# A change to a kernel

A Trainium2 kernel in raw Bass. Each change is traced through the code before it is run; then its result is given, and at the end why.

## The inputs

From the reference program:

~~~python
D_MODEL = 1024
BATCH = 1
SEQ = 256
DEPTH = 2
GRID_W = 64
CTX_LEN = 256
RET_HEADS = 4
RET_DK = 128
RET_DV = 256
RET_CHUNK = 128
RET_GAMMA_EXP0 = 5
NA_HEADS = 8
NA_DH = 64
NA_KH_MAX = 8
NA_KW = 16
FOU_GROUPS = 4
FOU_DG = 128
N_BRANCH = 3
D_FF = 2816
ROPE_BASE = 10000.0
LN_EPS = 1e-6
RET_QK_W = RET_HEADS * RET_DK
RET_V_W = RET_HEADS * RET_DV
NA_W = NA_HEADS * NA_DH
FOU_W = FOU_GROUPS * FOU_DG
SPLIT_SIZES = (RET_QK_W, RET_QK_W, RET_V_W, RET_V_W, NA_W, NA_W, NA_W, FOU_W, N_BRANCH * D_MODEL)
SPLIT_POINTS = tuple(sum(SPLIT_SIZES[:i + 1]) for i in range(len(SPLIT_SIZES) - 1))
D_IN = sum(SPLIT_SIZES)
DEEPNORM_ALPHA = (2 * DEPTH) ** 0.25
DEEPNORM_BETA = (8 * DEPTH) ** -0.25
kernel_name = 'hybrid_retention_natten_fnet_prefix_trunk'
~~~

The reference program's inputs, by name, type and shape:

~~~text
x: float32 [1, 256, 1024]
c: float32 [1, 1024]
ctx: float32 [1, 256, 1024]
c_ctx: float32 [1024]
ada_w: float32 [2, 1024, 9216]
ada_b: float32 [2, 9216]
ln_w: float32 [2, 3, 1024]
ln_b: float32 [2, 3, 1024]
ffa_w1: float32 [2, 1024, 2816]
ffa_w3: float32 [2, 1024, 2816]
ffa_w2: float32 [2, 2816, 1024]
mix_w_in: float32 [2, 1024, 8192]
ret_decay_logit: float32 [2, 2, 4]
ret_gn_w: float32 [2, 1024]
ret_gn_b: float32 [2, 1024]
ret_w_out: float32 [2, 1024, 1024]
na_rpb: float32 [2, 8, 15, 31]
na_w_out: float32 [2, 512, 1024]
fou_w_out: float32 [2, 512, 1024]
mix_w_o: float32 [2, 1024, 1024]
ffb_w1: float32 [2, 1024, 2816]
ffb_w3: float32 [2, 1024, 2816]
ffb_w2: float32 [2, 2816, 1024]
~~~

## The kernel

This version passes the check below. Parts that the changes do not touch are left out, as marked.

~~~python
import itertools
from contextlib import ExitStack
import concourse.bass as bass
from concourse import mybir
F32 = mybir.dt.float32
F32R = mybir.dt.float32r
ALU = mybir.AluOpType
ACT = mybir.ActivationFunctionType
AXX = mybir.AxisListType.X
P = 128
D = 1024
KD = D // P
SEQ = CTX = 256
TOK = SEQ + CTX
NT = TOK // P
LT = SEQ // P
DEPTH = 2
FF = 2816
KF = FF // P
GRID_W = 64
ROWS = SEQ // GRID_W
RH, DK, DV = 4, 128, 256
NH, DH = 8, 64
FG = 4
RPB_R, RPB_C = 15, 31
TAB = 128
EPS = 1e-6
ALPHA = float((2 * DEPTH) ** 0.25)
C_RQ, C_RK, C_RV, C_RG = 0, 512, 1024, 2048
C_NQ, C_NK, C_NV, C_FU, C_GT = 3072, 3584, 4096, 4608, 5120
RING = 4
TAIL = RING
UN = 1024
FFN_IT = KF // 2
SUBS = 3 * DEPTH
AR = 2
FFN_ADA = (2, 1, 1, 2, 1, 1, 0) * 3 + (0,)
N_FIRST = 2 * KD
N_FFN = FFN_IT * 4
def plan():
    at, u = {}, 0
    def put(name, n):
        nonlocal u
        at[name] = u
        u += n
    put("first", N_FIRST)
    for l in range(DEPTH):
        put(("w13", 3 * l), N_FFN)
        put(("w2", 3 * l), KF)
        put(("ret_in", l), 4 * 4)
        put(("rv", l), 8)
        put(("fu", l), 4)
        put(("na_in", l), 2 * 4)
        put(("nv", l), 4)
        put(("merge", l), 8 * 5)
        put(("wo", l), 8)
        put(("w13", 3 * l + 2), N_FFN)
        put(("w2", 3 * l + 2), KF)
    at["end"] = u
    return at
def trunk(nc, io, out):
    AT = plan()
    END = AT["end"]
    ctx = ExitStack()
    with ctx:
        def sem(name):
            return ctx.enter_context(nc.semaphore(name))
        def sb(name, shape, dt=F32, scope=ctx):
            return scope.enter_context(nc.sbuf_tensor(name, shape, dt))
        ps = ctx.enter_context(nc.psum_tensor("ps", [P, 8, 512], F32))
        x = sb("x_res", [P, NT, D])
        raw = sb("raw", [P, RING, UN])
# ... lines 73 to 93 left out
        c2 = sb("c2", [P, 2, KD])
# ... lines 95 to 101 left out
        def transition(scope):
            return (sb("lnw" + scope.tag, [P, D], scope=scope), sb("lnb" + scope.tag, [P, D], scope=scope),
                    sb("tA" + scope.tag, [P, 2, D], scope=scope), sb("tB" + scope.tag, [P, NT, D], scope=scope))
# ... lines 105 to 150 left out
        tab = nc.dram_tensor("rpb_table", [DEPTH, NH, RPB_R, TAB], F32).ap()
        loaded = [sem(f"loaded{i}") for i in range(RING)]
        w_rounded, w_split, unit_done = sem("w_rounded"), sem("w_split"), sem("unit_done")
        c_in, ident_in, const_in, pad_zero, pad_in, tab_in, dist_in, dft_in, adab_in = [
            sem(n) for n in ("c_in", "ident_in", "const_in", "pad_zero", "pad_in", "tab_in", "dist_in", "dft_in", "adab_in")]
        x_in, tables_set, c_sig, c_silu = [sem(n) for n in ("x_in", "tables_set", "c_sig", "c_silu")]
        lg_abs, lg_exp, lg_ready = sem("lg_abs"), sem("lg_exp"), sem("lg_ready")
        ada_loaded = [sem(f"ada_loaded{i}") for i in range(AR)]
        ada_step, adab_turned, adab_copied, adab_ready = [sem(n) for n in ("ada_step", "adab_turned", "adab_copied", "adab_ready")]
        gbias_in, first_mm, ada_mm, gate_ready, mods_ready = [sem(n) for n in ("gbias_in", "first_mm", "ada_mm", "gate_ready", "mods_ready")]
# ... lines 161 to 180 left out
        def tiles(i):
            return NT if i < SUBS - 2 else LT
        def htiles(i):
            return NT if i < SUBS - 1 else LT
        def post0(i):
            return sum(tiles(j) for j in range(i))
        def pre0(i):
            return sum(htiles(j) for j in range(i))
        def y0(i):
            return sum(tiles(j) - 1 for j in range(i))
        def width(i):
            return tiles(i) * P
        def mid(l):
            return TOK if l < DEPTH - 1 else SEQ
        ffns = [i for i in range(SUBS) if i % 3 != 1]
        def ff0(i):
            return KF * ffns.index(i)
        def stage0(i):
            return sum(KF if j % 3 != 1 else KD for j in range(i))
        IN_A = 28
        r_items = [[(h, s) for h in range(RH) for s in range(2 if l < DEPTH - 1 else 1)] for l in range(DEPTH)]
        n_items = [[(h, s, q) for h in range(NH) for s in range(2 if l < DEPTH - 1 else 1) for q in range(LT)]
                   for l in range(DEPTH)]
        f_items = [[(gr, s) for gr in range(FG) for s in range(2 if l < DEPTH - 1 else 1)] for l in range(DEPTH)]
        r0 = [0, len(r_items[0])]
        n0 = [0, len(n_items[0])]
        f0 = [0, len(f_items[0])]
        N_CONST = 10
        SCORE_BANKS = (0, 1, 6)
        def streams(i):
            return 2 if tiles(i) == NT else 1
        def early(l):
            return 2 // (len(r_items[l]) // RH)
        def key_n(item):
            return TOK if item[1] == 0 else CTX
        def chunks(i):
            return [(i, 2)] + ([(i + 1, 0), (i + 1, 1)] if i + 1 < SUBS else [])
        def ada0(i):
            return KD * sum(len(chunks(j)) for j in range(i))
        def gate_halves(i):
            return 2 * sum(streams(j) for j in range(i))
        def chunk_streams(s, w):
            return streams(s) if w == 2 else htiles(s) // LT
        def ada_sums(i):
            return gate_halves(i) + 2 * i
        MERGE_ADA = KD + 2
        ada_ops = list(itertools.accumulate((chunk_streams(s, w) for i in range(SUBS) for s, w in chunks(i) for _ in range(KD)),
                                            initial=0))
        def load_bias(queue, l, h):
            for r in range(ROWS):
                row = (l * NH + h) * RPB_R + 7 - r
                src = bass.AP(tab.tensor, offset=row * TAB, ap=[[1, GRID_W], [TAB, ROWS], [1, GRID_W]])
                part = (r % 2) * GRID_W
                queue.dma_start(bias[part:part + GRID_W, h % 2, r // 2, :].rearrange("p (r c) -> p r c", r=ROWS), src)\
                     .then_inc(bias_in[h % 2], 16)
        block = ctx.enter_context(nc.Block())
        @block.sync
        def _(sp):
            def unit(u, src):
                if u >= N_FIRST + RING:
                    sp.wait_ge(w_split, u - RING + 1)
                elif u >= RING:
                    sp.wait_ge(unit_done, u - RING + 1)
                s = u % RING
                k = src.shape[1]
                sp.dma_start(raw[:, s, :].rearrange("p (k n) -> p k n", k=k), src).then_inc(loaded[s], 16)
            def ada_load(i, n):
                s, w = chunks(i)[n // KD]
                kt, m = n % KD, ada0(i) + n
                if m >= AR:
                    sp.wait_ge(ada_step, ada_ops[m - AR + 1])
                sp.dma_start(araw[:, m % AR, :], io["ada_w"][s // 3, kt * P:(kt + 1) * P, bass.ds((s % 3 * 3 + w) * D, D)])\
                  .then_inc(ada_loaded[m % AR], 16)
            def gate_bias(i):
                if i:
                    sp.wait_ge(gate_ready, gate_halves(i))
                c = (i % 3 * 3 + 2) * D
                sp.dma_start(gbias[:], io["ada_b"][i // 3, c:c + D].partition_broadcast(P)).then_inc(gbias_in, 16)
            def rows(w, c0, n, k0=0, k1=KD):
                return w[k0 * P:k1 * P, bass.ds(c0, n)].rearrange("(k p) n -> p k n", p=P)
            sp.dma_start(c2[:, 0, :], io["c"].rearrange("a (k p) -> p (a k)", p=P), allow_slow_non_contiguous=True).then_inc(c_in, 16)
            sp.dma_start(c2[:, 1, :], io["c_ctx"].rearrange("(k p) -> p k", p=P), allow_slow_non_contiguous=True).then_inc(c_in, 16)
            for u in range(N_FIRST):
                unit(u, rows(io["ada_w"][0], u * P, P))
            def ln_params(i, T):
                lnw, lnb = T[0], T[1]
                if i % 3 == 1:
                    sp.wait_ge(unit_done, AT["wo", i // 3])
                elif i >= 1:
                    sp.wait_ge(ff_mul, 2 + ff0(i) + 1)
                sp.dma_start(lnw[:], io["ln_w"][i // 3, i % 3].partition_broadcast(P)).then_inc(ln_in, 16)
                sp.dma_start(lnb[:], io["ln_b"][i // 3, i % 3].partition_broadcast(P)).then_inc(ln_in, 16)
            def ffn(i):
                l, w = i // 3, "ffa" if i % 3 == 0 else "ffb"
                w1, w3, w2 = io[w + "_w1"][l], io[w + "_w3"][l], io[w + "_w2"][l]
                u = AT["w13", i]
                gate_bias(i)
                n_ada = KD * len(chunks(i))
                issued = 0
                for p in range(KF):
                    unit(u + 2 * p, rows(w1, p * P, P))
                    upto = min(n_ada, sum(FFN_ADA[:max(p - 4, 0)]) + AR)
                    for n in range(issued, upto):
                        ada_load(i, n)
                    issued = upto
                    unit(u + 2 * p + 1, rows(w3, p * P, P))
# ... lines 287 to 339 left out
            for t in range(LT):
                sp.wait_ge(x_ready, post0(SUBS - 1) + t + 1)
                sp.dma_start(out[0, t * P:(t + 1) * P, :], x[:, t, :]).then_inc(stored, 16)
            sp.wait_ge(stored, 16 * LT)
        @block.scalar
        def _(act):
            A = nc.scalar
            def rounded(u):
                if u >= END:
                    return
                s = u % RING
                act.wait_ge(loaded[s], 16 * (u // RING + 1))
                act.wait_ge(unit_done, u - RING + 1)
                A.activation(wh[:, s, :], raw[:, s, :], ACT.Copy).then_inc(w_rounded, 1)
            def norm(i, tB, u):
                def pre_scale(t):
                    act.wait_ge(pre_rstd, pre0(i) + t + 1)
                    A.activation(tB[:, t], x[:, t], ACT.Identity, scale=mv[:, 1, t, 2:3],
                                 bias=mv[:, 1, t, 3:4]).then_inc(pre_norm, 1)
                def modulate(t):
                    act.wait_ge(h_turned, pre0(i) + t + 1)
                    y = ps[:, 2 * t:2 * t + 2].rearrange("p a n -> p (a n)").rearrange("p (k n) -> p k n", k=KD)
                    s = t // LT
                    for k in range(KD):
                        ins = A.activation(tB[:, t, k * P:(k + 1) * P], y[:, k], ACT.Identity, scale=modT[:, i % 2, 1, k, s:s + 1],
                                           bias=modT[:, i % 2, 0, k, s:s + 1])
                    ins.then_inc(h_mod, 1)
                def round_h(t):
                    if t < NT - 1:
                        act.wait_ge(h_mod, (NT - 1) * i + t + 1)
                    else:
                        act.wait_ge(h_mod_last, i + 1)
                    A.activation(hh[:, :, t * P:(t + 1) * P], tB[:, t].rearrange("p (k n) -> p k n", k=KD),
                                 ACT.Copy).then_inc(h_hi, 1)
                n = htiles(i)
                if i == 0:
                    for t in range(n):
                        pre_scale(t)
                    for j in range(RING):
                        rounded(N_FIRST + j)
                else:
                    for t in range(LT):
                        pre_scale(t)
                        for j in range(2):
                            rounded(u + 2 * t + j)
                act.wait_ge(mods_ready, 2 * (i + 1))
                for t in range(LT):
                    modulate(t)
                    round_h(t)
                if i > 0:
                    for t in range(LT, n):
                        pre_scale(t)
                for t in range(LT, n):
                    if t < NT - 1:
                        modulate(t)
                    round_h(t)
            def form_b(i, u, src, n, ready, base, per):
                N = width(i)
                sh_ = (stage_m if i % 3 == 1 else stage_f)[0]
                for k0 in range(n):
                    if k0 >= TAIL:
                        rounded(u + RING + k0 - TAIL)
                    act.wait_ge(ready, base + per * (k0 + 1))
                    if k0 >= TAIL:
                        act.wait_ge(unit_done, u + k0 - TAIL + 1)
                    A.activation(sh_[:, k0 % TAIL, 0:N], src[:, k0, 0:N], ACT.Copy).then_inc(stage_hi, 1)
            def ffn(i):
                N = htiles(i) * P
                u, m = AT["w13", i], ff0(i)
                for p in range(KF):
                    v, j = u + 2 * p, p % 2
                    rounded(v + 4)
                    act.wait_ge(unit_done, v + 1)
                    act.wait_ge(ff_mul, m + p + 1)
                    A.activation(T_ffn[2][:, j, 0:N], ps[:, 2 * j, 0:N], ACT.Sigmoid).then_inc(ff_sig, 1)
                    rounded(v + 5)
                form_b(i, AT["w2", i], g, KF, ff_mul, 2 + m, 1)
            def decay(l, h):
                f, b = 2 * l * RH + h, (2 * l + 1) * RH + h
                act.wait_ge(dec_arg, RH * l + h + 1)
                if RH * l + h >= 1:
                    act.wait_ge(dec_ready, RH * l + h)
                A.activation(dec[:, h % 2, 0:2], dec[:, h % 2, 0:2], ACT.Exp)
                A.activation(dec2[:], dist[:, 2], ACT.Exp, scale=small[:, 5, f:f + 1])
                A.activation(dec[:, h % 2, 2:4], dist[:, 3], ACT.Exp, scale=small[:, 5, b:b + 1]).then_inc(dec_exp, 1)
            def retention(l):
                items, b = r_items[l], r0[l]
                per = len(items) // RH
                for h in range(1, early(l)):
                    decay(l, h)
                for t in range(len(items)):
                    act.wait_ge(r_out, b + t + 1)
                    if t >= 1:
                        act.wait_ge(r_var, b + t)
                    A.activation(rq2[:], ps[:, 4 + t % 3].rearrange("p (a n) -> p a n", a=2), ACT.Square).then_inc(r_sq, 1)
                    if t + 2 < len(items) and (t + 2) % per == 0 and (t + 2) // per >= early(l):
                        decay(l, (t + 2) // per)
# ... lines 437 to 460 left out
            def mixer(l):
                i, N = 3 * l + 1, mid(l)
                u = AT["ret_in", l]
                for j in range(16):
                    rounded(u + 4 + j)
                act.dma_start(dist[:], io["k_dist"]).then_inc(dist_in, 16)
                act.dma_start(dft_d[:], io["k_dft_d"]).then_inc(dft_in, 16)
                act.dma_start(dft_n[:], io["k_dft_n"]).then_inc(dft_in, 16)
                for p in range(4):
                    act.wait_ge(in_copied, 4 + IN_A * l + 2 * p + 2)
# ... lines 471 to 493 left out
                for t in range(NT):
                    act.wait_ge(*((nv_tile, (NT - 1) * l + t + 1) if t < NT - 1 else (unit_done, u + 4)))
                    A.copy(nv[:, t], ps[:, t]).then_inc(nv_copied, 1)
                attention(l, N)
# ... lines 498 to 500 left out
                def gate(v, mm, w):
                    act.wait_ge(unit_done, v + 2 * w + 1)
                    act.wait_ge(g_sum, 40 * l + 5 * mm + 2 * w + 1)
                    A.activation(sg[:, w, 0:N], ps[:, (0, 2, 5)[w], 0:N], ACT.Sigmoid).then_inc(g_sig, 1)
# ... lines 505 to 517 left out
            for t in range(LT):
                act.dma_start(x[:, t, :], io["x"][0, t * P:(t + 1) * P, :]).then_inc(x_in, 16)
                act.dma_start(x[:, LT + t, :], io["ctx"][0, t * P:(t + 1) * P, :]).then_inc(x_in, 16)
            act.wait_ge(c_in, 32)
            A.activation(c2s[:], c2[:], ACT.Sigmoid).then_inc(c_sig, 1)
            act.dma_start(ident[:], io["k_ident"]).then_inc(ident_in, 16)
            for l in range(DEPTH):
                act.dma_start(adarow[:, l, :], io["ada_b"][l].rearrange("(r c) -> r c", c=P)).then_inc(adab_in, 16)
            act.wait_ge(pad_zero, 1)
            for l in range(DEPTH):
                act.dma_start(pad[:, l, 48:48 + RPB_C], io["na_rpb"][l].rearrange("h r c -> (h r) c")).then_inc(pad_in, 16)
            norm(0, T_ffn[3], N_FIRST)
            for dst, name in ((flip, "k_flip"), (swap, "k_swap"), (ropeC, "k_rope_c"), (ropeS, "k_rope_s"), (wmask, "k_wmask")):
                act.dma_start(dst[:], io[name]).then_inc(const_in, 16)
            for l in range(DEPTH):
                act.dma_start(gnw[:, l, :], io["ret_gn_w"][l].rearrange("(k p) -> p k", p=P), allow_slow_non_contiguous=True).then_inc(const_in, 16)
                act.dma_start(gnb[:, l, :], io["ret_gn_b"][l].rearrange("(k p) -> p k", p=P), allow_slow_non_contiguous=True).then_inc(const_in, 16)
            act.dma_start(lgt[:], io["ret_decay_logit"].rearrange("l d h -> (l d h)").partition_broadcast(P)).then_inc(const_in, 16)
            act.wait_ge(pad_in, 16 * DEPTH)
            for l in range(DEPTH):
# ... lines 538 to 552 left out
        def _(pool):
            G = nc.gpsimd
            steps = [0]
            def link(ins):
                steps[0] += 1
                ins.then_inc(pool_step, 1)
                pool.wait_ge(pool_step, steps[0])
            def rstd(which, t, done):
                m = mv[:, which, t]
                link(G.tensor_scalar(m[:, 1:2], m[:, 1:2], EPS, None, ALU.add))
                ins = G.tensor_tensor(m[:, 2:3], m[:, 1:2], nhalf[:, 0:1], ALU.pow)
                if which == 0:
                    ins.then_inc(done, 1)
                    return
                link(ins)
                link(G.tensor_tensor(m[:, 3:4], m[:, 0:1], m[:, 2:3], ALU.mult))
                G.tensor_scalar(m[:, 3:4], m[:, 3:4], -1.0, None, ALU.mult).then_inc(done, 1)
            def norm(i, post, pre):
                npost, npre = tiles(i - 1) if post else 0, htiles(i) if pre else 0
                for t in range(max(npost, npre) + 1):
                    if t < npost:
                        pool.wait_ge(post_stat, post0(i - 1) + t + 1)
                        rstd(0, t, post_rstd)
                    if 1 <= t <= npre:
                        pool.wait_ge(pre_stat, pre0(i) + t)
                        rstd(1, t - 1, pre_rstd)
# ... lines 579 to 595 left out
        def _(dve):
            V = nc.vector
            steps = [0]
            def link(ins):
                steps[0] += 1
                ins.then_inc(dve_step, 1)
                dve.wait_ge(dve_step, steps[0])
            def f(ap):
                return ap.bitcast(F32)
            def split(u):
                if u >= END:
                    return
                dve.wait_ge(w_rounded, u + 1)
                s = u % RING
                V.tensor_tensor(wl[:, s, :], raw[:, s, :], f(wh[:, s, :]), ALU.subtract).then_inc(w_split, 1)
            def ada(i, n):
                s, w = chunks(i)[n // KD]
                kt, m = n % KD, ada0(i) + n
                dve.wait_ge(ada_loaded[m % AR], 16 * (m // AR + 1))
                for st in range(chunk_streams(s, w)):
                    c = c2[:, st, kt:kt + 1]
                    if kt == 0:
                        if m:
                            dve.wait_ge(ada_mm, ada_sums(i) + (0, gate_halves(i + 1) - gate_halves(i), gate_halves(i + 1) - gate_halves(i) + 1)[n // KD])
                        ins = V.tensor_scalar(acc[:, st], araw[:, m % AR], c, None, ALU.mult)
                    else:
                        dve.wait_ge(ada_step, ada_ops[m - 1] + st + 1)
                        ins = V.scalar_tensor_tensor(out=acc[:, st], in0=araw[:, m % AR], scalar=c, in1=acc[:, st], op0=ALU.mult, op1=ALU.add)
                    ins.then_inc(ada_step, 1)
            def take_gates(i, st, banks):
                dve.wait_ge(gbias_in, 16 * (i + 1))
                for h in range(2):
                    dve.wait_ge(ada_mm, ada_sums(i) + 2 * st + h + 1)
                    w = slice(h * 512, (h + 1) * 512)
                    V.scalar_tensor_tensor(out=gateB[:, st, w], in0=ps[:, banks[h], :], scalar=float(DV), in1=gbias[:, w], op0=ALU.mult,
                                           op1=ALU.add).then_inc(gate_ready, 1)
            def take_mods(s, w, bank, scale):
                ns = htiles(s) // LT
                c = s % 3 * 3 * KD + w * KD
                y = ps[:, bank, w * 2 * KD:(w + 1) * 2 * KD].rearrange("p (k s) -> p k s", k=KD)
                b = adaT[:, s // 3, c:c + KD].unsqueeze(2).broadcast_to([P, KD, ns])
                V.scalar_tensor_tensor(out=modT[:, s % 2, w, :, 0:ns], in0=y[:, :, 0:ns], scalar=scale, in1=b, op0=ALU.mult,
                                       op1=ALU.add).then_inc(mods_ready, 1)
            def next_mods(i, w, bank):
                dve.wait_ge(ada_mm, ada_sums(i + 1) - 1 + w)
                take_mods(i + 1, w, bank, float(DV))
            def norm(i, T, post, pre, y_done):
# ... lines 643 to 646 left out
                def stats(src, which, t, done):
                    for k in range(2):
                        ins = V.bn_stats(st[:, which, t % 2, 6 * k:6 * k + 6], src[:, k * 512:(k + 1) * 512])
                    link(ins)
                    V.bn_aggr(mv[:, which, t, 0:2], st[:, which, t % 2, 0:12]).then_inc(done, 1)
                def residual(t):
                    a = tA[:, t % 2]
                    if t < tiles(i - 1) - 1:
                        dve.wait_ge(y_tile, y0(i - 1) + t + 1)
                    else:
                        dve.wait_ge(unit_done, y_done)
                    dve.wait_ge(gate_ready, gate_halves(i))
                    link(V.scalar_tensor_tensor(out=a, in0=ps[:, 2 * t:2 * t + 2].rearrange("p a n -> p (a n)"),
                                                scalar=1.0 if (i - 1) % 3 == 1 else 0.5, in1=gateB[:, t // LT], op0=ALU.mult, op1=ALU.mult))
                    link(V.scalar_tensor_tensor(out=a, in0=x[:, t], scalar=ALPHA, in1=a, op0=ALU.mult, op1=ALU.add))
                    stats(a, 0, t, post_stat)
                def affine(t):
                    a = tA[:, t % 2]
                    dve.wait_ge(post_rstd, post0(i - 1) + t + 1)
                    link(V.scalar_tensor_tensor(out=a, in0=a, scalar=mv[:, 0, t, 0:1], in1=lnw[:], op0=ALU.subtract, op1=ALU.mult))
                    V.scalar_tensor_tensor(out=x[:, t], in0=a, scalar=mv[:, 0, t, 2:3], in1=lnb[:], op0=ALU.mult,
                                           op1=ALU.add).then_inc(x_ready, 1)
                    dve.wait_ge(x_ready, post0(i - 1) + t + 1)
                def rest(t):
                    dve.wait_ge(h_hi, pre0(i) + t + 1)
                    V.tensor_tensor(hl[:, :, t * P:(t + 1) * P], tB[:, t].rearrange("p (k n) -> p k n", k=KD),
                                    f(hh[:, :, t * P:(t + 1) * P]), ALU.subtract).then_inc(h_lo, 1)
                def modulate(t):
                    dve.wait_ge(h_turned, pre0(i) + t + 1)
                    dve.wait_ge(mods_ready, 2 * (i + 1))
                    y = ps[:, 2 * t:2 * t + 2].rearrange("p a n -> p (a n)").rearrange("p (k n) -> p k n", k=KD)
                    s = t // LT
                    for k in range(KD):
                        ins = V.tensor_scalar(tB[:, t, k * P:(k + 1) * P], y[:, k], modT[:, i % 2, 1, k, s:s + 1],
                                              modT[:, i % 2, 0, k, s:s + 1], ALU.mult, ALU.add)
                    ins.then_inc(h_mod_last, 1)
                def front(t):
                    if post:
                        affine(t)
                    if pre and t < npre:
                        stats(x[:, t], 1, t, pre_stat)
                if i == 0:
                    dve.wait_ge(x_in, 16 * NT)
                    for t in range(npre):
                        front(t)
                    dve.wait_ge(adab_turned, DEPTH)
                    V.tensor_copy(adaT[:].rearrange("p l r -> p (l r)"), ps[:, 6, 0:DEPTH * 72]).then_inc(adab_copied, 1)
                    dve.wait_ge(adab_copied, 1)
                    for l in range(DEPTH):
                        b = adaT[:, l].rearrange("p (s w k) -> p s w k", w=3, k=KD)[:, :, 1, :]
                        ins = V.tensor_scalar(b, b, 1.0, None, ALU.add)
                    link(ins)
                    for w in range(2):
                        dve.wait_ge(unit_done, (w + 1) * KD)
                        take_mods(0, w, 7 - 2 * w, 1.0)
                    for j in range(RING):
                        split(N_FIRST + j)
                    for t in range(LT):
                        rest(t)
                else:
                    u = y_done
                    residual(0)
                    residual(1)
                    front(0)
                    if npost > LT:
                        residual(2)
                    front(1)
                    if pre:
                        split(u)
                        split(u + 1)
                    if npost > LT:
                        residual(3)
                    if pre:
# ... lines 720 to 729 left out
            def form_b(i, u, src, n):
                N, b = width(i), stage0(i)
                sh_, sl_ = stage_m if i % 3 == 1 else stage_f
                for k0 in range(n):
                    if k0 >= TAIL:
                        split(u + RING + k0 - TAIL)
                    dve.wait_ge(stage_hi, b + k0 + 1)
                    V.tensor_tensor(sl_[:, k0 % TAIL, 0:N], src[:, k0, 0:N], f(sh_[:, k0 % TAIL, 0:N]), ALU.subtract).then_inc(stage_lo, 1)
            def ffn(i):
                N = htiles(i) * P
                u, m = AT["w13", i], ff0(i)
                n_ada, n = KD * len(chunks(i)), 0
                for p in range(KF):
# ... lines 743 to 748 left out
                    dve.wait_ge(ff_gate, m + p + 1)
                    dve.wait_ge(unit_done, v + 2)
                    V.tensor_tensor(g[:, p, 0:N], sgb, ps[:, 2 * j + 1, 0:N], ALU.mult).then_inc(ff_mul, 1)
                    if p == 7:
# ... lines 753 to 763 left out
            def rope(l, k):
                t = kq[:, k, 0:SEQ]
                dve.wait_ge(rope_mm, 8 * l + k + 1)
                V.tensor_tensor(rq2[:, k % 2], ps[:, 5 + k % 2, 0:SEQ], ropeS[:], ALU.mult)
                link(V.tensor_tensor(t, t, ropeC[:], ALU.mult))
                V.tensor_tensor(t, t, rq2[:, k % 2], ALU.add).then_inc(rope_done, 1)
            def dec_first(l, h):
                ff_, bb = 2 * l * RH + h, (2 * l + 1) * RH + h
                d = dec[:, h % 2, 0:2]
                link(V.tensor_scalar(d, dist[:, 0], small[:, 5, ff_:ff_ + 1], None, ALU.mult))
                V.scalar_tensor_tensor(out=d, in0=dist[:, 1], scalar=small[:, 5, bb:bb + 1], in1=d, op0=ALU.mult,
                                       op1=ALU.add).then_inc(dec_arg, 1)
            def decays(l):
                dve.wait_ge(dist_in, 16 * (l + 1))
                for h in range(early(l)):
                    dec_first(l, h)
# ... lines 780 to 795 left out
                def variance(t):
                    dve.wait_ge(r_var, b + t + 1)
                    V.tensor_scalar(rve[:, t % 2], ps[:, 7, SEQ:SEQ + LT], EPS, None, ALU.add).then_inc(r_vare, 1)
                def diagonal(t):
                    dve.wait_ge(r_rstd, b + t + 1)
                    for q in range(LT):
                        ins = V.tensor_scalar(rr[:, t % 2, q], ident[:], rve[:, t % 2, q:q + 1], float(DV), ALU.mult, ALU.mult)
                    ins.then_inc(r_diag, 1)
                def scale(t):
                    dve.wait_ge(r_spread, b + t + 1)
                    V.tensor_copy(rsp[:], ps[:, 7, 0:SEQ]).then_inc(r_taken, 1)
                    dve.wait_ge(r_taken, b + t + 1)
                    dve.wait_ge(r_sq, b + t + 1)
                    for a in range(2):
                        ins = V.tensor_tensor(ro[:, a], ps[:, 4 + t % 3, a * SEQ:(a + 1) * SEQ], rsp[:], ALU.mult)
                    ins.then_inc(r_used, 1)
                    dve.wait_ge(r_used, b + t + 1)
                def finish(t):
                    h, s = items[t]
                    for a in range(2):
                        k = 2 * h + a
                        ins = V.tensor_scalar(ro[:, a], ro[:, a], gnw[:, l, k:k + 1], gnb[:, l, k:k + 1], ALU.mult, ALU.add)
                    link(ins)
                    w = rgz[:, 2 * h:2 * h + 2, s * SEQ:(s + 1) * SEQ]
                    V.tensor_tensor(w, w, ro[:], ALU.mult).then_inc(r_fin, 1)
# ... lines 821 to 839 left out
                def invert(t):
                    dve.wait_ge(n_exp, b + t + 1)
                    if t >= 3:
                        dve.wait_ge(n_turn, b + t - 2)
                    link(V.reciprocal(nmax[:, t % 3, 3:4], nmax[:, t % 3, 2:3]))
                    V.tensor_scalar(jd[:, t % 3], flip[:] if items[t][1] == 0 else ident[:], nmax[:, t % 3, 3:4], None,
                                    ALU.mult).then_inc(n_jd, 1)
                def maximum(t):
                    h, s, q = items[t]
                    y = ps[:, SCORE_BANKS[t % 3]]
                    dve.wait_ge(n_score, b + t + 1)
                    if s == 0:
                        if q == 0:
                            dve.wait_ge(bias_masked, NH * l + h + 1)
                        link(V.tensor_tensor(y[:, 0:SEQ], y[:, 0:SEQ], bias[:, h % 2, q], ALU.add))
                    link(V.tensor_reduce(nmax[:, t % 3, 0:1], y[:, 0:key_n(items[t])], AXX, ALU.max))
                    V.tensor_scalar(nmax[:, t % 3, 1:2], nmax[:, t % 3, 0:1], -1.0, None, ALU.mult).then_inc(n_max, 1)
# ... lines 857 to 867 left out
            def copy_in(dst, u, idx):
                dve.wait_ge(unit_done, u + 1)
                V.tensor_copy(dst, ps[:, idx % 4, 0:dst.shape[-1]]).then_inc(in_copied, 1)
            def mixer(l):
# ... lines 872 to 890 left out
                for t in range(NT):
                    if t < NT - 1:
                        dve.wait_ge(rv_tile, (NT - 1) * l + t + 1)
                    else:
                        dve.wait_ge(unit_done, u + KD)
                    y = ps[:, 2 * t:2 * t + 2].rearrange("p a n -> p (a n)").rearrange("p (h n) -> p h n", h=RH)
                    m = vmean[:, t % 2]
                    link(V.tensor_reduce(m, y, AXX, ALU.add))
                    link(V.tensor_scalar(m, m, 1.0 / DV, None, ALU.mult))
                    V.tensor_tensor(rv[:, t].rearrange("p (h n) -> p h n", h=RH), y,
                                    m.unsqueeze(2).broadcast_to([P, RH, DV]), ALU.subtract).then_inc(rv_copied, 1)
                retention(l)
                for j in range(4):
# ... lines 904 to 921 left out
                for j in range(4):
                    split(u + 4 + j + 4)
                    dve.wait_ge(unit_done, u + 4 + j + 1)
                    d = nkq[:, 1, j]
                    ins = V.tensor_scalar(d[:, 0:SEQ].rearrange("p (r c) -> p r c", c=GRID_W)[:, :, ::-1],
# ... lines 927 to 942 left out
                for mm in range(KD):
                    v, q = u + 5 * mm, 5 + 40 * l + 5 * mm
                    z = rgz[:, mm, 0:N]
                    def gated(w, out, bank, uu):
                        dve.wait_ge(g_sig, 3 + 24 * l + 3 * mm + w + 1)
                        dve.wait_ge(unit_done, v + uu)
                        V.tensor_tensor(out, sg[:, w, 0:N], ps[:, bank, 0:N], ALU.mult).then_inc(g_sum, 1)
                    split(v + 4)
# ... lines 951 to 957 left out
                        gated(w, sg[:, w, 0:N], bank, 4)
                        dve.wait_ge(g_sum, q + 2 + 2 * n)
                        V.tensor_tensor(z, z, sg[:, w, 0:N], ALU.add).then_inc(g_sum, 1)
                        dve.wait_ge(g_sum, q + 3 + 2 * n)
                    if mm == 3:
                        next_mods(i, 0, 6)
                    if mm == 7:
                        next_mods(i, 1, 7)
                    else:
                        for n in range(2):
                            ada(i, MERGE_ADA + 2 * mm + n)
                form_b(i, AT["wo", l], rgz, KD)
            dve.sem_inc(ff_mul, 2)
            dve.sem_inc(in_copied, 4)
            dve.sem_inc(g_sum, 5)
            dve.sem_inc(w_split, N_FIRST)
            dve.wait_ge(c_sig, 1)
            V.tensor_tensor(c2[:], c2[:], c2s[:], ALU.mult).then_inc(c_silu, 1)
            norm(0, T_ffn, False, True, 0)
            dve.wait_ge(lg_exp, 1)
            link(V.tensor_scalar(small[:, 2], small[:, 1], 2.0, None, ALU.add))
            link(V.reciprocal(small[:, 3], small[:, 2]))
            link(V.tensor_tensor(small[:, 2], small[:, 1], small[:, 3], ALU.mult))
            link(V.tensor_tensor(small[:, 3], small[:, 2], small[:, 2], ALU.mult))
            link(V.tensor_scalar(small[:, 4], small[:, 3], 1.0 / 15, None, ALU.mult))
            for c in (13, 11, 9, 7, 5, 3):
                link(V.scalar_tensor_tensor(out=small[:, 4], in0=small[:, 4], scalar=1.0 / c, in1=small[:, 3],
                                            op0=ALU.add, op1=ALU.mult))
            link(V.tensor_scalar(small[:, 4], small[:, 4], 1.0, -2.0, ALU.add, ALU.mult))
            link(V.tensor_tensor(small[:, 4], small[:, 4], small[:, 2], ALU.mult))
            V.scalar_tensor_tensor(out=small[:, 5], in0=lgt[:], scalar=0.0, in1=small[:, 4], op0=ALU.min,
                                   op1=ALU.add).then_inc(lg_ready, 1)
            dve.wait_ge(lg_ready, 1)
            for l in range(DEPTH):
                ffn(3 * l)
                norm(3 * l + 1, T_ffn, True, True, AT["ret_in", l])
                mixer(l)
                norm(3 * l + 2, T_mix, True, True, AT["w13", 3 * l + 2])
                ffn(3 * l + 2)
                norm(3 * l + 3, T_ffn, True, 3 * l + 3 < SUBS, AT["w13", 3 * l + 3] if 3 * l + 3 < SUBS else END)
        @block.tensor
        def _(pe):
            T = nc.tensor
            def three(out, a, b, start, stop):
                T.matmul(out, a[0], b[0], start=start, stop=False)
                T.matmul(out, a[0], b[1], start=False, stop=False)
                return T.matmul(out, a[1], b[0], start=False, stop=stop)
            def ready(u):
                pe.wait_ge(w_split, u + 1)
            def form_a(u, bank, src, n, kts=KD, row=0, last=True, n0=0):
                s = u % RING
                if row == 0:
                    ready(u)
                for kt in range(kts):
                    c = (row + kt) * P
                    ins = three(ps[:, bank, n0:n], (wh[:, s, c:c + P], wl[:, s, c:c + P]),
                                (src[0][:, kt, n0:n], src[1][:, kt, n0:n]), kt == 0, kt == kts - 1)
                if last:
                    ins.then_inc(unit_done, 1)
            def first(u):
                s, w, k = u % RING, u // KD, u % KD
                pe.wait_ge(loaded[s], 16 * (u // RING + 1))
                c = 2 * (w * KD + k)
                for kt in range(KD):
                    ins = T.matmul(ps[:, 7 - 2 * w, c:c + 2], raw[:, s, kt * P:(kt + 1) * P], c2[:, :, kt], start=kt == 0, stop=kt == KD - 1)
                ins.then_inc(unit_done, 1)
            def ada_gates(i, st, banks):
                pe.wait_ge(ada_step, ada_ops[ada0(i) + KD])
                for h in range(2):
                    T.matmul(ps[:, banks[h], :], mean256[:], acc[:, st, h * 512:(h + 1) * 512], start=True, stop=True).then_inc(ada_mm, 1)
            def ada_mods(i, w, bank):
                pe.wait_ge(ada_step, ada_ops[ada0(i) + (w + 2) * KD])
                for k in range(KD):
                    for st in range(htiles(i + 1) // LT):
                        c = 2 * (w * KD + k) + st
                        ins = T.matmul(ps[:, bank, c:c + 1], acc[:, st, k * P:(k + 1) * P], mean256[:, 0:1], start=True, stop=True)
                ins.then_inc(ada_mm, 1)
            def turn(i, t):
                tB = (T_mix if i % 3 == 2 else T_ffn)[3]
                pe.wait_ge(pre_norm, pre0(i) + t + 1)
                for k in range(KD):
                    ins = T.transpose(ps[:, 2 * t + k // 4, (k % 4) * P:(k % 4 + 1) * P], tB[:, t, k * P:(k + 1) * P], ident[:])
                ins.then_inc(h_turned, 1)
            def begin(i, units):
                if i:
                    turn(i, 0)
                    turn(i, 1)
                pe.wait_ge(h_lo, pre0(i) + LT)
                if htiles(i) == LT:
                    for u, bank in units:
# ... lines 1048 to 1057 left out
            def form_b(i, u, n, made, count):
                b = stage0(i)
                sh_, sl_ = stage_m if i % 3 == 1 else stage_f
                def product(k0, t, first=False, last=False):
                    s = (u + k0) % RING
                    a = (sh_[:, k0 % TAIL, t * P:(t + 1) * P], sl_[:, k0 % TAIL, t * P:(t + 1) * P])
                    for h in range(2):
                        w = slice(h * 512, (h + 1) * 512)
                        ins = three(ps[:, 2 * t + h, :], a, (wh[:, s, w], wl[:, s, w]), first, last)
                    return ins
                def staged(k0):
                    pe.wait_ge(w_split, u + k0 + 1)
                    pe.wait_ge(stage_lo, b + k0 + 1)
                staged(0)
                late = (0, 1) if i % 3 != 1 else (2, 3)
                for t in [t for t in range(tiles(i)) if t not in late] + [t for t in range(tiles(i)) if t in late]:
                    if t == late[0]:
                        pe.wait_ge(made, count)
                    ins = product(0, t, first=True)
                ins.then_inc(unit_done, 1)
                for k0 in range(1, n - TAIL):
                    staged(k0)
                    for t in range(tiles(i)):
                        ins = product(k0, t)
                    ins.then_inc(unit_done, 1)
                for t in range(tiles(i)):
                    for k0 in range(n - TAIL, n):
# ... lines 1085 to 1087 left out
                        if t == tiles(i) - 1:
                            ins.then_inc(unit_done, 1)
                        elif k0 == n - 1:
                            ins.then_inc(y_tile, 1)
            def ffn(i):
# ... lines 1093 to 1095 left out
                for p in range(KF):
# ... lines 1097 to 1104 left out
                    if i + 1 < SUBS and p == 13:
                        pe.wait_ge(gate_ready, gate_halves(i + 1))
                        ada_mods(i, 0, 4)
                    if i + 1 < SUBS and p == 20:
                        ada_mods(i, 1, 5)
                pe.wait_ge(gate_ready, gate_halves(i + 1))
                if i + 1 < SUBS:
                    pe.wait_ge(mods_ready, 2 * (i + 2))
                form_b(i, AT["w2", i], KF, ff_mul, 2 + m + KF)
            def token_form(u, n, width_, tile_done, between={}):
                kt_per = UN // width_
                def product(k, t):
                    s = (u + k) % RING
                    for kk in range(kt_per):
                        kt = k * kt_per + kk
                        a = (hh[:, kt, t * P:(t + 1) * P], hl[:, kt, t * P:(t + 1) * P])
                        for h in range(width_ // 512):
                            w = slice(kk * 512 + h * 512, kk * 512 + (h + 1) * 512)
                            ins = three(ps[:, t * (width_ // 512) + h, :], a, (wh[:, s, w], wl[:, s, w]),
                                        kt == 0, kt == KD - 1)
                    return ins
                for k in range(n - TAIL):
                    ready(u + k)
                    for t in range(NT):
                        ins = product(k, t)
                    ins.then_inc(unit_done, 1)
                for t in range(NT):
                    for k in range(n - TAIL, n):
# ... lines 1133 to 1135 left out
                        if t == NT - 1:
                            ins.then_inc(unit_done, 1)
                        elif k == n - 1:
                            ins.then_inc(tile_done, 1)
# ... lines 1140 to 1143 left out
                def scores(t):
                    h, s = items[t]
                    if t >= 2:
                        pe.wait_ge(r_prob, b + t - 1)
                    for j, kt in enumerate(range(NT) if s == 0 else range(LT, NT)):
                        ins = T.matmul(ps[:, 2 * (t % 2) + j // 2, (j % 2) * SEQ:(j % 2 + 1) * SEQ],
                                       kq[:, h, kt * P:(kt + 1) * P], kq[:, 4 + h, s * SEQ:(s + 1) * SEQ],
                                       start=True, stop=True)
                    ins.then_inc(r_score, 1)
                def values(t):
                    h, s = items[t]
                    pe.wait_ge(r_prob, b + t + 1)
                    if t >= 3:
                        pe.wait_ge(r_used, b + t - 2)
                    kts = list(range(NT) if s == 0 else range(LT, NT))
                    for a in range(2):
                        for j, kt in enumerate(kts):
                            c = h * DV + a * P
                            ins = T.matmul(ps[:, 4 + t % 3, a * SEQ:(a + 1) * SEQ], rv[:, kt, c:c + P], rp[:, t % 2, j],
                                           start=j == 0, stop=j == len(kts) - 1)
                    ins.then_inc(r_out, 1)
                def variance(t):
                    pe.wait_ge(r_sq, b + t + 1)
                    if t >= 1:
                        pe.wait_ge(r_taken, b + t)
                    for q in range(LT):
                        for a in range(2):
                            ins = T.matmul(ps[:, 7, SEQ + q:SEQ + q + 1], rq2[:, a, q * P:(q + 1) * P], mean256[:, 0:1],
                                           start=a == 0, stop=a == 1)
                    ins.then_inc(r_var, 1)
                def spread(t):
                    pe.wait_ge(r_diag, b + t + 1)
                    T.matmul(ps[:, 7, 0:SEQ], mean256[:], rr[:, t % 2].rearrange("p q n -> p (q n)"), start=True, stop=True)\
                     .then_inc(r_spread, 1)
# ... lines 1178 to 1196 left out
                def scores(t):
                    h, s, q = items[t]
                    if t >= 3:
                        pe.wait_ge(n_exp, b + t - 2)
                    p0 = DH * (h % 2)
                    c = s * SEQ + q * P
                    T.matmul(ps[:, SCORE_BANKS[t % 3], 0:key_n(items[t])], nkq[p0:p0 + DH, 1, h // 2, c:c + P],
                             nkq[p0:p0 + DH, 0, h // 2, s * SEQ:TOK], start=True, stop=True).then_inc(n_score, 1)
                def turned(t):
                    pe.wait_ge(n_jd, b + t + 1)
                    if t >= 2:
                        pe.wait_ge(n_turnc, b + t - 1)
                    for j in range(key_n(items[t]) // P):
                        w = slice(j * P, (j + 1) * P)
                        ins = T.matmul(ps[:, 2 + t % 2, w], prob[:, t % 3, w], jd[:, t % 3], start=True, stop=True)
                    ins.then_inc(n_turn, 1)
                def values(t):
                    h, s, q = items[t]
                    pr = h // 2
                    pe.wait_ge(n_turnc, b + t + 1)
                    if t % (2 * per) == 0 and pr >= 2:
                        pe.wait_ge(n_lo, 4 * l + pr - 1)
                    p0, c = DH * (h % 2), s * SEQ + q * P
                    kts = list(range(NT) if s == 0 else range(LT, NT))
                    for j, kt in enumerate(kts):
                        ins = T.matmul(ps[p0:p0 + DH, 4 + pr % 2, c:c + P], nv[:, kt, h * DH:(h + 1) * DH],
                                       probT[:, t % 2, j * P:(j + 1) * P], start=j == 0, stop=j == len(kts) - 1)
                    ins.then_inc(n_out, 1)
# ... lines 1225 to 1231 left out
            def mixer(l):
                i, N, src = 3 * l + 1, mid(l), (hh, hl)
                c0 = IN_A * l + 1
                def inputs(u, idx, n, fresh=True):
                    for j in range(4):
                        if j or fresh:
                            pe.wait_ge(in_copied, c0 + idx + j)
                            form_a(u + j, j, src, n)
                        if KD < idx + j < 2 * KD:
                            rope(idx + j - KD - 1)
                def rope(k):
                    pe.wait_ge(in_copied, c0 + 3 + KD + k + 1)
                    if k >= 2:
                        pe.wait_ge(rope_done, 8 * l + k - 1)
                    T.matmul(ps[:, 5 + k % 2, 0:SEQ], swap[:], kq[:, k, 0:SEQ], start=True, stop=True).then_inc(rope_mm, 1)
# ... lines 1247 to 1294 left out
                pe.wait_ge(nv_copied, NT * (l + 1))
                pe.wait_ge(gate_ready, gate_halves(i + 1))
                attention(l)
                u = AT["merge", l]
# ... lines 1299 to 1314 left out
                        pe.wait_ge(n_lo, 4 * (l + 1))
                    form_a(v + 3, 3, (ah, al), N, kts=4, last=False)
                    form_a(v + 3, 4, (fh, fl), N, kts=4, row=4)
                    pe.wait_ge(g_sig, sgn + 3)
                    form_a(v + 4, 5, src, N)
                pe.wait_ge(mods_ready, 2 * (i + 2))
                form_b(i, AT["wo", l], KD, g_sum, 5 + 40 * (l + 1))
            pe.wait_ge(c_silu, 1)
            for u in range(RING):
                first(u)
            pe.wait_ge(ident_in, 16)
            pe.wait_ge(adab_in, 16 * DEPTH)
            for l in range(DEPTH):
                T.transpose(ps[:, 6, l * 72:(l + 1) * 72], adarow[:, l, :], ident[0:72, 0:72]).then_inc(adab_turned, 1)
            for u in range(RING, N_FIRST):
                first(u)
            turn(0, 0)
            turn(0, 1)
            pe.wait_ge(mods_ready, 2)
            pe.wait_ge(adab_copied, 1)
            turn(0, 2)
            turn(0, 3)
            for l in range(DEPTH):
                ffn(3 * l)
                mixer(l)
                ffn(3 * l + 2)
def constants():
    import numpy as np
    f32 = np.float32
    k = {"k_ident": np.eye(P, dtype=f32)}
    flip = np.zeros((P, P), f32)
    for r in range(P // GRID_W):
        for c in range(GRID_W):
            flip[r * GRID_W + GRID_W - 1 - c, r * GRID_W + c] = 1
    k["k_flip"] = flip
    swap = np.zeros((P, P), f32)
    C, S = np.zeros((P, SEQ), f32), np.zeros((P, SEQ), f32)
# ... lines 1352 to 1382 left out
_INS = ['x', 'c', 'ctx', 'c_ctx', 'ada_w', 'ada_b', 'ln_w', 'ln_b', 'ffa_w1', 'ffa_w3', 'ffa_w2', 'mix_w_in',
        'ret_decay_logit', 'ret_gn_w', 'ret_gn_b', 'ret_w_out', 'na_rpb', 'mix_w_o',
        'ffb_w1', 'ffb_w3', 'ffb_w2']
def kernel(**inputs):
# ... lines 1387 to 1390 left out
    arrays, io = {}, {}
    both = [("na_fou_w_out", np.concatenate([inputs["na_w_out"], inputs["fou_w_out"]], axis=1))]
    for name, a in [(n, inputs[n]) for n in _INS] + both + list(constants().items()):
        a = np.ascontiguousarray(a)
        arrays[f"in_{name}"] = a
        io[name] = nc.dram_tensor(f"in_{name}", a.shape, mybir.dt.from_np(a.dtype), kind="ExternalInput").ap()
    out = nc.dram_tensor("out_0", (1, SEQ, D), F32, kind="ExternalOutput").ap()
# ... lines 1398 to 1401 left out
~~~

## The check

Each version is built for the chip and then run in the instruction-level simulator with its race detector on. The run must end, and the outputs must be finite and agree with the reference within bounds. A version can fail by a data race, a semaphore race, a deadlock, NaN or inf, wrong values, a read of memory that it has not written, or a refusal by the build. The simulator fills memory that was never written with NaN and refuses most reads of bytes that still belong to an earlier tile.

## Change 1, to the kernel above

~~~diff
--- before.py
+++ after.py
@@ -35,7 +35,7 @@
 SUBS = 3 * DEPTH
 AR = 2
 FFN_ADA = (2, 1, 1, 2, 1, 1, 0) * 3 + (0,)
-N_FIRST = 2 * KD
+N_FIRST = KD
 N_FFN = FFN_IT * 4
 def plan():
     at, u = {}, 0
@@ -214,17 +214,19 @@
         def key_n(item):
             return TOK if item[1] == 0 else CTX
         def chunks(i):
+            if i < 0:
+                return [(0, 0)]
             return [(i, 2)] + ([(i + 1, 0), (i + 1, 1)] if i + 1 < SUBS else [])
         def ada0(i):
-            return KD * sum(len(chunks(j)) for j in range(i))
+            return KD * sum(len(chunks(j)) for j in range(-1, i))
         def gate_halves(i):
             return 2 * sum(streams(j) for j in range(i))
         def chunk_streams(s, w):
             return streams(s) if w == 2 else htiles(s) // LT
         def ada_sums(i):
-            return gate_halves(i) + 2 * i
+            return 1 + gate_halves(i) + 2 * i
         MERGE_ADA = KD + 2
-        ada_ops = list(itertools.accumulate((chunk_streams(s, w) for i in range(SUBS) for s, w in chunks(i) for _ in range(KD)),
+        ada_ops = list(itertools.accumulate((chunk_streams(s, w) for i in range(-1, SUBS) for s, w in chunks(i) for _ in range(KD)),
                                             initial=0))
         def load_bias(queue, l, h):
             for r in range(ROWS):
@@ -261,7 +263,8 @@
             sp.dma_start(c2[:, 0, :], io["c"].rearrange("a (k p) -> p (a k)", p=P), allow_slow_non_contiguous=True).then_inc(c_in, 16)
             sp.dma_start(c2[:, 1, :], io["c_ctx"].rearrange("(k p) -> p k", p=P), allow_slow_non_contiguous=True).then_inc(c_in, 16)
             for u in range(N_FIRST):
-                unit(u, rows(io["ada_w"][0], u * P, P))
+                ada_load(-1, u)
+                unit(u, rows(io["ada_w"][0], D + u * P, P))
             def ln_params(i, T):
                 lnw, lnb = T[0], T[1]
                 if i % 3 == 1:
@@ -686,9 +689,13 @@
                     if pre and t < npre:
                         stats(x[:, t], 1, t, pre_stat)
                 if i == 0:
+                    ada(-1, 0)
                     dve.wait_ge(x_in, 16 * NT)
                     for t in range(npre):
                         front(t)
+                        ada(-1, 1 + t)
+                    for n in range(1 + npre, KD):
+                        ada(-1, n)
                     dve.wait_ge(adab_turned, DEPTH)
                     V.tensor_copy(adaT[:].rearrange("p l r -> p (l r)"), ps[:, 6, 0:DEPTH * 72]).then_inc(adab_copied, 1)
                     dve.wait_ge(adab_copied, 1)
@@ -696,9 +703,10 @@
                         b = adaT[:, l].rearrange("p (s w k) -> p s w k", w=3, k=KD)[:, :, 1, :]
                         ins = V.tensor_scalar(b, b, 1.0, None, ALU.add)
                     link(ins)
-                    for w in range(2):
-                        dve.wait_ge(unit_done, (w + 1) * KD)
-                        take_mods(0, w, 7 - 2 * w, 1.0)
+                    dve.wait_ge(unit_done, N_FIRST)
+                    take_mods(0, 1, 5, 1.0)
+                    dve.wait_ge(ada_mm, 1)
+                    take_mods(0, 0, 7, float(DV))
                     for j in range(RING):
                         split(N_FIRST + j)
                     for t in range(LT):
@@ -973,6 +981,7 @@
             dve.sem_inc(w_split, N_FIRST)
             dve.wait_ge(c_sig, 1)
             V.tensor_tensor(c2[:], c2[:], c2s[:], ALU.mult).then_inc(c_silu, 1)
+            dve.wait_ge(c_silu, 1)
             norm(0, T_ffn, False, True, 0)
             dve.wait_ge(lg_exp, 1)
             link(V.tensor_scalar(small[:, 2], small[:, 1], 2.0, None, ALU.add))
@@ -1015,11 +1024,11 @@
                 if last:
                     ins.then_inc(unit_done, 1)
             def first(u):
-                s, w, k = u % RING, u // KD, u % KD
+                s = u % RING
                 pe.wait_ge(loaded[s], 16 * (u // RING + 1))
-                c = 2 * (w * KD + k)
+                c = 2 * (KD + u)
                 for kt in range(KD):
-                    ins = T.matmul(ps[:, 7 - 2 * w, c:c + 2], raw[:, s, kt * P:(kt + 1) * P], c2[:, :, kt], start=kt == 0, stop=kt == KD - 1)
+                    ins = T.matmul(ps[:, 5, c:c + 2], raw[:, s, kt * P:(kt + 1) * P], c2[:, :, kt], start=kt == 0, stop=kt == KD - 1)
                 ins.then_inc(unit_done, 1)
             def ada_gates(i, st, banks):
                 pe.wait_ge(ada_step, ada_ops[ada0(i) + KD])
@@ -1330,6 +1339,7 @@
                 first(u)
             turn(0, 0)
             turn(0, 1)
+            ada_mods(-1, 0, 7)
             pe.wait_ge(mods_ready, 2)
             pe.wait_ge(adab_copied, 1)
             turn(0, 2)
~~~

### Trace

1. The diff, hunk by hunk.
- `N_FIRST`: 16 becomes 8. It moves every later unit number in `plan()`, the ring of `raw`, and the presets of `w_split`.
- `chunks`, `ada0`, `ada_sums`, `ada_ops`: an entry for i = -1, `[(0, 0)]`, is put before the others; `ada_sums` grows by 1.
- SP start: `ada_load(-1, u)` into `araw`, and `unit(u)` now takes columns `D + u * P`. Semaphores `ada_loaded`, `ada_step`, `loaded`.
- DVE `norm(0)`: eight calls `ada(-1, n)` into `acc`, interleaved with the statistics.
- DVE `norm(0)`: `take_mods(0, 1, 5, 1.0)` after `unit_done`, then `take_mods(0, 0, 7, float(DV))` after `ada_mm`.
- DVE start: an added `dve.wait_ge(c_silu, 1)`.
- PE `first`: always bank 5, columns 16 to 31.
- PE start: `ada_mods(-1, 0, 7)` between `turn(0, 1)` and `pe.wait_ge(mods_ready, 2)`.

2. The index tables. `ada0(-1)` sums over an empty range and is 0; `ada0(0)` is 8; `ada0(1)` is 8 + 24 = 32. `chunk_streams(0, 0)` is `htiles(0) // LT` = 4 // 2 = 2, so the first eight loads cost two DVE operations each: `ada_ops[0]` = 0, `ada_ops[1]` = 2, `ada_ops[8]` = 16. The next chunk is (0, 2), with `streams(0)` = 2 because `tiles(0)` is `NT`, so `ada_ops[16]` = 32. `ada_sums(0)` = 1, `ada_sums(1)` = 1 + 4 + 2 = 7. These agree with one sum product for i = -1, then four gate halves and two modulation products for i = 0.

3. Units and the ring. Do the shorter first units break the ring? For u = 4, `unit` waits `unit_done` at 1, and `first(0)` supplies it. For u = 8 to 11, `u >= RING` asks for `unit_done` 5 to 8, which `first(4)` to `first(7)` supply. For u = 12 the branch `u >= N_FIRST + RING` asks `w_split` at 9; the preset `dve.sem_inc(w_split, N_FIRST)` gives 8 and `split(8)` the ninth. The preset of `w_rounded` is in left-out lines. The ring arithmetic is consistent.

4. The new loads. `ada_load(-1, 0)` and `(-1, 1)` need no wait. For m = 2 the wait is `ada_step >= ada_ops[1]` = 2, both operations of load 0, which frees slot 0. For m = 7 it is `ada_ops[6]` = 12, the operations of loads 0 to 5, the last of which used slot 1. The source columns are `(0 * 3 + 0) * D`, the shift columns, while `unit` takes the scale columns from `D`. Can SP and DVE block each other here? DVE's `ada(-1, 0)` needs `c_silu` and load 0. The sigmoid on ScalarE behind `c_silu` needs `c_in`, which SP issues first, and the x loads are on the ScalarE queue. PE frees `raw` slots after `c_silu`. No cycle appears here.

5. The DVE operations of `ada(-1, n)`. For n = 0, m = 0: `if m:` is false, so no wait on `ada_mm`, and `acc[:, st]` is written by `V.tensor_scalar(acc[:, st], araw[:, m % AR], c, None, ALU.mult)`. For n = 1, st = 0: wait `ada_step >= ada_ops[0] + 1` = 1, that is the earlier write of `acc[:, 0]`; st = 1 waits 2. For n = 7, st = 1: wait `ada_ops[6] + 2` = 14, the end of load 6. The Trainium skill's VectorE page says a same-engine read after write is not made safe by the drain, and these semaphore waits close it. `c2` is written just before on the same engine, and the added `dve.wait_ge(c_silu, 1)` orders that read. The call pattern is n = 0, then 1 to 4 with `npre` = 4, then 5, 6, 7: all eight. After them `ada_step` stands at 16.

6. Bank 5. `first(u)` writes columns `2 * (8 + u)`, so 16 to 31. `take_mods(0, 1, 5, 1.0)` reads `ps[:, 5, 16:32]` after `unit_done` reaches 8, the last `first`. DVE's copy from bank 6 waits `adab_turned`, and PE is by then on bank 5. The read and the writes do not meet. `mods_ready` becomes 1.

7. The product for the shift. DVE then runs `dve.wait_ge(ada_mm, 1)`. `ada_mm` is incremented by `ada_gates` and `ada_mods`; the first such call in PE's printed program order is `ada_mods(-1, 0, 7)`. PE reaches it after `turn(0, 0)` and `turn(0, 1)`, whose `pre_norm` comes from ScalarE's `pre_scale`, which depends on the statistics alone, so PE arrives. Its first line is `pe.wait_ge(ada_step, ada_ops[ada0(i) + (w + 2) * KD])`. With i = -1 and w = 0 this is `ada_ops[0 + 2 * 8]` = `ada_ops[16]` = 32. Is 32 reachable there?

8. For i >= 0 the offset `(w + 2) * KD` steps over the gate chunk `(i, 2)` and then the shift chunk. `chunks(-1)` has no gate chunk: its only chunk ends at load 8, where `ada_ops[8]` = 16. The diff leaves the line in `ada_mods` as it was. So the wait asks for the 16 operations of i = -1 and the next 16, those of chunk (0, 2).

9. Who could make those 16? `ada_step` is raised only by `ins.then_inc(ada_step, 1)` in `ada` among the printed lines. The DVE main program is printed at this point: presets for `ff_mul`, `in_copied`, `g_sum`, `w_split`, none for `ada_step`, then `norm(0, T_ffn, False, True, 0)`, then the decay constants, then `ffn(0)`, which belongs to sublayer 0's ada operations (the call lines are left out). DVE is still inside `norm(0)`, at `dve.wait_ge(ada_mm, 1)`. Even a call `ada(0, 0)` would itself wait `ada_mm >= ada_sums(0)` = 1, since m = 8 is nonzero. So operation 17 requires `ada_mm` 1, and `ada_mm` 1 requires operation 32.

10. The other engines. ScalarE stops in `norm` at `act.wait_ge(mods_ready, 2)`, with `mods_ready` at 1, after its `rounded` calls. SP goes on with the FFN's units until `w_split` holds it, because `split(8)` comes after the blocked wait on DVE. No engine can release the pair.

11. Remaining places. `ada_mods` would write bank 7, columns 0 to 15, and `take_mods(0, 0, 7, ...)` reads those; `modT` scale by `float(DV)` matches `mean256` as in `next_mods`. Where `mean256` is written is left out, but PE does not reach a read of it before the block. Of the accesses that do run first, `araw`, `acc`, `raw` and banks 5 and 6 were ordered in steps 3 to 6.

12. Forecast: DVE waits on `ada_mm` 1 and PE waits on `ada_step` 32 with only 16 operations possible before it. It does not depend on the schedule, and no race was found among the accesses before it. The run should stop in a deadlock near its start.

Verdict before the run: it deadlocks (chance of passing: 2 in 100).

### Result

The version deadlocked.

~~~text
DeadlockException: Deadlock detected!
simulate(): machine quiescent with 59 timeline(s) still parked — deadlock:
  core 0 I-1346: parked on SemWait { wait: SyncWait { sync_type: semaphore, id: 133, ant_name: Some("mods_ready"), wait_mode: sem_ge_imm, wait_value: Some(2), wait_reg: None }, receive_overhead_ns: 4 }
  core 0 I-4101: parked on SemWait { wait: SyncWait { sync_type: semaphore, id: 136, ant_name: Some("post_stat"), wait_mode: sem_ge_imm, wait_value: Some(1), wait_reg: None }, receive_overhead_ns: 35 }
  core 0 I-4453: parked on SemWait { wait: SyncWait { sync_type: semaphore, id: 131, ant_name: Some("ada_mm"), wait_mode: sem_ge_imm, wait_value: Some(1), wait_reg: None }, receive_overhead_ns: 7 }
[cut]
~~~

## Trying a fix

Steps 7 to 9 found this fault. The message's `ada_mm` wait at 1 is DVE's wait before the shift modulation, and `mods_ready` at 2 matches step 10. The printed part omits PE's `ada_step` wait at 32; the repair must make it 16, the end of the only chunk of i = -1.

~~~diff
--- before.py
+++ after.py
@@ -1036,5 +1036,5 @@
                     T.matmul(ps[:, banks[h], :], mean256[:], acc[:, st, h * 512:(h + 1) * 512], start=True, stop=True).then_inc(ada_mm, 1)
             def ada_mods(i, w, bank):
-                pe.wait_ge(ada_step, ada_ops[ada0(i) + (w + 2) * KD])
+                pe.wait_ge(ada_step, ada_ops[min(ada0(i) + (w + 2) * KD, ada0(i + 1))])
                 for k in range(KD):
                     for st in range(htiles(i + 1) // LT):
~~~

For i = -1 the index becomes min(16, 8) = 8, so PE waits for 16, which the eight calls supply before DVE waits on `ada_mm`. For i >= 0 the bound `ada0(i + 1)` is 24 loads past `ada0(i)`, so the old indices 16 and 24 stand. The later sums, `ada_sums(0)` = 1 and onward, agree. The remaining risk is the earlier read of `mean256` and use of `acc`, whose setup is left out; it is likely ordered through `pre_norm`. Chance of passing: 77 in 100.

The patched version passed the check.

The run confirms that the threshold of 16 frees PE; the patched version was not run on a chip. It cures the fault, adds no order and gives up nothing of the change. It passed with the left-out setup of `mean256` and `acc`, on which the forecast guessed. "For i >= 0" is too wide: `chunks(5)` has one chunk, 8 loads, but `if i + 1 < SUBS` keeps `ada_mods` from it. 16 and 24 are offsets from `ada0(i)`.

## Why change 1 failed

The deciding rule, from the code, is that a wait needs increments that do not depend on it. Before the change these lines were safe because `ada_mods` was never called with -1: both modulation chunks of sublayer 0 (shift and scale) came through `first` and `unit_done`. By the code a chip would hang as well (not run).

The trace in hindsight. Steps 7 to 9 decided it, and their numbers hold when recounted. Step 10 fits the message. The pass settles, for the simulator, the `mean256` write left open in step 11 and the `w_rounded` preset in step 3, both in left-out lines. Step 9 rested partly on the left-out calls of `ada` in `ffn`, but `norm(0)` precedes them on DVE.

To carry over. When a schedule helper gets an entry whose chunks differ in number or order from the others, re-evaluate every wait threshold that indexes its tables with a fixed offset, for that entry. Compare it with the increments its producer can issue before it depends on the waiter.
